# A change to a kernel

A Trainium2 kernel in raw Bass. Each change is traced through the code before it is run; then its result is given, and at the end why.

## The inputs

From the reference program:

~~~python
D_MODEL = 1024
BATCH = 1
SEQ = 256
DEPTH = 2
PLE_DIM = 256
ROPE_THETA = 500000.0
NORM_EPS = 1e-6
Q_BLOCK = 128
DA_HEADS = 4
DA_DQK = 64
DA_DV = 2 * DA_DQK
DA_ROT = DA_DQK // 4
SSD_HEADS = 8
SSD_HEADDIM = 64
SSD_DINNER = SSD_HEADS * SSD_HEADDIM
SSD_GROUPS = 2
SSD_DSTATE = 128
SSD_CONV = 4
SSD_CHUNK = 128
SSD_CONV_DIM = SSD_DINNER + 2 * SSD_GROUPS * SSD_DSTATE
GLA_HEADS = 4
GLA_DK = 64
GLA_DV = 128
GLA_GATE_RANK = 16
GLA_GATE_NORMALIZER = 16.0
GLA_CHUNK = 64
DA_WIDTH = DA_HEADS * DA_DV
GLA_WIDTH = GLA_HEADS * GLA_DV
MIX_WIDTH = DA_WIDTH + SSD_DINNER + GLA_WIDTH
D_FF = -(-8 * D_MODEL // (3 * 256)) * 256
IN_SIZES = (
    DA_HEADS * 2 * DA_DQK,
    DA_HEADS * 2 * DA_DQK,
    DA_WIDTH,
    SSD_DINNER,
    SSD_CONV_DIM,
    SSD_HEADS,
    GLA_HEADS * GLA_DK,
    GLA_HEADS * GLA_DK,
    GLA_WIDTH,
    GLA_WIDTH,
    GLA_GATE_RANK,
)
IN_COLS = sum(IN_SIZES)
IN_SPLITS = tuple(int(v) for v in np.cumsum(IN_SIZES)[:-1])
DEPTH_2 = 4
def setup_inputs(seed=0):
    out = dict(first_inputs(seed))
    for name, value in second_inputs(seed + 1).items():
        if name != "x":
            out[name + "_2"] = value
    return out
def setup_inputs(seed=0):
    import zlib
    import numpy as np
    out = dict(_drawn_inputs(seed))
    spreads = {}
    factors = {'da_q_norm': 5.793,
     'da_k_norm': 5.641,
     'da_lambda_q1': 4.074,
     'da_lambda_k2': 3.647,
     'da_sub_norm': 5.756,
     'ssd_conv_b': 2.928,
     'ssd_norm': 4.26,
     'gla_b_gate': 8.0,
     'gla_norm': 7.303,
     'ffn_norm': 3.312,
     'norm_gain_2': 7.431,
     'moba_qk_gain_2': 8.0,
     'swa_qk_gain_2': 8.0,
     'swa_sinks_2': 200.0}
    for name, (base, spread) in spreads.items():
        noise = np.random.default_rng([zlib.crc32(name.encode()), seed]).standard_normal(out[name].shape)
        drawn = base * np.exp(spread * noise) if base else spread * noise
        out[name] = __import__('jax').numpy.asarray(drawn.astype(out[name].dtype))
    for name, factor in factors.items():
        out[name] = (out[name] * factor).astype(out[name].dtype)
    return out
~~~

## The kernel

This version passes the check below. Parts that the changes do not touch are left out, as marked.

~~~python
import math
from contextlib import ExitStack
import numpy as np
import concourse.bass as bass
from concourse import mybir
F32 = mybir.dt.float32
F32R = mybir.dt.float32r
BF16 = mybir.dt.bfloat16
I32 = mybir.dt.int32
ALU = mybir.AluOpType
ACT = mybir.ActivationFunctionType
AX = mybir.AxisListType.X
P = 128
D = 1024
KT = D // P
S = 256
TT = S // P
# ... lines 18 to 28 left out
TWO_PI_PARTS = (6.28125, 0.0019340515136718750, 1.2556659146e-06)
def constants():
    p = np.arange(P)
    q = np.arange(P)
    ident = np.eye(P)
    ones = np.ones((P, P))
    halves = (p[:, None] // 64 == q[None, :] // 64) * 1.0
# ... lines 36 to 53 left out
    ang = (np.arange(S, dtype=np.float32)[None, :] * inv2[p % 32][:, None]).astype(np.float32)
    cos2, sin2 = np.cos(ang.astype(np.float64)), np.sin(ang.astype(np.float64))
    inv1 = (np.float32(500000.0) ** (-np.arange(0, 16, 2, dtype=np.float32) / np.float32(16))).astype(np.float32)
    inv = np.where(p % 64 < 16, inv1[p % 8], 0.0)[:, None]
# ... lines 58 to 60 left out
    at, cols = {}, 0
    for name, a in parts.items():
        at[name] = (cols, cols + a.shape[1])
# ... lines 64 to 86 left out
ADA_BLOCK = ADA_SLOTS * P
# ... lines 88 to 117 left out
def schedule():
    phases, at = [], {}
# ... lines 120 to 125 left out
    def split(uses):
        return {f"{k}{n}": u for n, u in enumerate(uses) for k in ("slot", "high", "unit_done")}
    def norm(split="", **more):
# ... lines 129 to 138 left out
        early = split == "att" and prior != "setup"
# ... lines 140 to 157 left out
        counts.update(high2=0, unit_done2=0)
        phase("att", counts, att=kind, n=n, next={}, **more)
    def add(**more):
        phase("add", dict(x_ready=4, tiles_done=3), **more)
    def ffn(ada, **more):
# ... lines 163 to 165 left out
        counts.update(ada_sums=n, ada_stored=n, **slots(SLOT_ADA, [n] * ADA_SLOTS))
        start = dict(at)
        phase("ffn", counts, ada=ada, start=start, att=None, **more)
        add(gate=None if more["stack"] == 1 else (more["layer"], 5), last=("down_done", 0))
# ... lines 170 to 181 left out
        add(gate=None, last=("mix_done", 0))
        norm(gain=("ffn", l), split="ffn", layer=l, stack=1)
        ffn(l, layer=l, stack=1)
# ... lines 185 to 188 left out
        kind = ("sb", "moba", "swa")[l % 3]
        norm(gain=("two", l, 0), split="att", att=kind, layer=l)
        attention(kind, 8, layer=l)
        add(gate=(l, 2), last=("unit_done3", 0))
# ... lines 193 to 196 left out
def two_stacks(nc, a, table_dram, cols, out):
    phases = schedule()
    ctx = ExitStack()
    with ctx:
        ctx.enter_context(nc.allow_non_contiguous_dma(reason="small parameters"))
        def sb(name, shape, dt=F32):
            return ctx.enter_context(nc.sbuf_tensor(name, shape, dt))
        xT = sb("xT", [P, KT, S])
        hT = sb("hT", [P, KT, S])
        sqT = sb("sqT", [P, KT, S])
        x_rows = sb("x_rows", [P, TT, D])
# ... lines 208 to 210 left out
        pcol = sb("pcol", [P, 4, P])
        cos1 = sb("cos1", [P, S])
        sin1 = sb("sin1", [P, S])
# ... lines 214 to 220 left out
        ysq = sb("ysq", [P, 512])
# ... lines 222 to 228 left out
        attm = sb("attm", [P, 2, S])
        pos_i = sb("pos_i", [P, S], I32)
# ... lines 231 to 240 left out
        const = sb("const", [P, table_dram.shape[1]])
        ada_bias = pcol[:, 2:4, :].rearrange("p n c -> p (n c)")
# ... lines 243 to 254 left out
        c_act = sb("c_act", [P, KT])
        mod = sb("mod", [P, DEPTH_2, ADA_TILES])
        mod_flat = mod[:, :, :].rearrange("p l c -> p (l c)")
# ... lines 258 to 265 stand in the diff
        nmx = sb("nmx", [P, 4])
        sums = sb("sums", [P, 4])
        esink = sb("esink", [P, 4])
# ... lines 269 to 274 stand in the diff
        dif, mt = (sqT[:, 4 * n:4 * n + 4, :].rearrange("p (t a) s -> p t (a s)", t=TT) for n in range(2))
        wexp = sb("wexp", [P, 4])
# ... lines 277 to 284 left out
        acc = ctx.enter_context(nc.psum_tensor("acc", [P, KT, S], F32))
        bank = ctx.enter_context(nc.psum_tensor("bank", [P, 4, 512], F32))
        names = sorted({k for _, at, _ in phases for k in at if not k.startswith(("slot", "extra", "high", "unit_done"))})
        sem = {k: ctx.enter_context(nc.semaphore(k)) for k in names}
        slot_full = [ctx.enter_context(nc.semaphore(f"slot_full{n}")) for n in range(N_SLOTS)]
# ... lines 290 to 307 stand in the diff
            b, e = cols[name]
            return const[:, b + lo:(e if hi is None else b + hi)]
        def B(n, lo=0, hi=512):
            return bank[:, n, lo:hi]
        def per_head(ap, n):
            return ap.unsqueeze(2).broadcast_to([ap.shape[0], ap.shape[1], n])
        def per_tile(ap, n):
            return ap.unsqueeze(1).broadcast_to([ap.shape[0], n, ap.shape[1]])
# ... lines 316 to 321 left out
        CONV_B, C_ROW, SSD_G = 96, 112, 120
        CONV_W, B_GATE, GLA_G, DA_SUB, DA_Q, DA_K, MOBA_G, SWA_G = 0, 64, 68, 70, 72, 74, 76, 78
        N_B = 80
        def qk_gains(kind, l):
            q, k = {"da": (DA_Q + l, DA_K + l), "moba": (MOBA_G, MOBA_G + 1), "swa": (SWA_G, SWA_G + 1)}[kind]
            return pcol[:, 1, q:q + 1], pcol[:, 1, k:k + 1]
        def rows(n, lo, hi):
            return prow[lo:hi, n, :]
        def over(ap, shape):
            return ap.unsqueeze(0).broadcast_to(shape)
# ... lines 332 to 345 stand in the diff
            (rows(1, DA_SUB, DA_Q), a["da_sub_norm"]),
            (rows(1, DA_Q, DA_K).rearrange("r (u d) -> r u d", u=2), twice(a["da_q_norm"], 2)),
            (rows(1, DA_K, MOBA_G).rearrange("r (u d) -> r u d", u=2), twice(a["da_k_norm"], 2)),
            (rows(1, MOBA_G, SWA_G).rearrange("r (u d) -> r u d", u=2), twice(a["moba_qk_gain_2"][0], 2)),
# ... lines 350 to 356 stand in the diff
            (skip_all[:, :, :], over(a["ssd_d"], [P, DEPTH, 8])),
            (dt_bias[:, :, :], over(a["ssd_dt_bias"], [P, DEPTH, 8])),
# ... lines 359 to 364 left out
        def _(sp):
# ... lines 366 to 369 left out
            def load(n, dst, src, uses):
                sp.wait_ge(slot_used[n], uses)
                sp.dma_start(dst, src).then_inc(slot_full[n], 16)
            def ada_unit(ada, n, col, need):
                src = a["ada_w_2"][ada][2 * P * n:2 * P * n + 2 * P, bass.ds(col, ADA_BLOCK)]
# ... lines 375 to 380 left out
            def kv_load(w, n, kv, need):
                src = unit(w, KT, D + P * (n - 1) + 64 * kv, 64)
                sp.wait_ge(slot_used[n], need)
                for half in range(2):
                    sp.dma_start(mix_slot(n)[:, :, 64 * half:64 * half + 64], src).then_inc(slot_full[n], 16)
# ... lines 386 to 401 left out
            def mix_small(l, used):
                w = a["w_in"][l]
                sp.wait_ge(consts_ready, 1)
                sp.wait_ge(slot_used[SLOT_SMALL], used[SLOT_SMALL] + 1)
                sp.dma_start(w_small[:, :, 0:16], unit(w, KT, OFF_LR, 16)).then_inc(slot_full[SLOT_SMALL], 16)
                sp.dma_start(w_small[:, :, 32:40], unit(w, KT, OFF_DT, 8)).then_inc(slot_full[SLOT_SMALL], 16)
# ... lines 408 to 410 left out
            def first_load(kind, l, n, used):
                w, _, offs = att_weights(kind, l)
                need = used.get(f"slot{n}", 0) + 1
                if kind == "swa" and n:
                    kv_load(w, n, 0, need)
                else:
                    load(n, mix_slot(n), unit(w, KT, offs[n]), need)
# ... lines 418 to 421 left out
            def first_units(stack, l, used):
                for n, w in enumerate(ffn_weights(stack, l)[0:2]):
# ... lines 424 to 429 stand in the diff
                    _, wu, _ = ffn_weights(ph["stack"], ph["layer"])
# ... lines 431 to 437 stand in the diff
                    n, l = ph["n"], ph["layer"]
                    if ph["att"] == "sb":
# ... lines 440 to 448 left out
                    else:
# ... lines 450 to 459 left out
                        early = 3 if ph["att"] == "swa" else 2
# ... lines 461 to 482 left out
                elif kind == "ffn":
                    wg, wu, wd = ffn_weights(ph["stack"], ph["layer"])
                    ada = ph["ada"]
# ... lines 486 to 510 left out
                    for lo, hi in runs([block(i)[0] for i in range(NF // 2 - 1)], 1):
                        layer, first = block(lo)
                        with sp.Fori(0, hi - lo) as j:
                            cols = [sp.snap((2 * j + b) * P + (2 * lo + 1) * P) for b in range(2)]
                            rows = [sp.snap((2 * j + b) * P + 2 * lo * P) for b in range(2)]
                            need = [sp.snap(2 * j + (2 * lo + base[n] + n % 2 + n // 4)) for n in range(6)]
                            acol = aneed = None
                            if layer is not None:
                                acol = sp.snap(j * ADA_BLOCK + first)
                                aneed = [sp.snap(j + (lo + need_n)) for need_n in a_base]
                            two_steps(cols, rows, need, layer, acol, aneed)
                    i = NF // 2 - 1
                    two_steps([(NF - 1) * P, None], [(NF - 2) * P, (NF - 1) * P],
                              [2 * i + base[n] + n % 2 + n // 4 for n in range(6)], *block(i), [i + n for n in a_base], last=True)
# ... lines 525 to 533 stand in the diff
                pe.sem_inc(slot_used[n], 1)
            def wk(n, k):
                return wslot[:, n, P * k:P * k + P]
            def three(dst, w, cols, hi, lo, start, stop):
                pe.matmul(dst, w_hi[:, w, cols], hi, start=start, stop=False, skip_group_check=True)
# ... lines 539 to 559 left out
            def clear_acc():
                for m in range(4):
                    pe.matmul(acc[:, 2 * m:2 * m + 2, :].rearrange("p m s -> p (m s)"), zero[0:1, 0:P], zero[0:1, :],
                              start=True, stop=False, skip_group_check=True)
            def keep_warm(b, n):
                for _ in range(n):
                    pe.matmul(B(b, 0, 256), C("turn"), C("cos2"), start=True, stop=True)
# ... lines 567 to 583 stand in the diff
                    for dst, part, first in tiles:
                        pe.matmul(dst, w_hi[:, part, k_cols(k)], h_hi[:, k, :], start=(first and k == 0), stop=False, skip_group_check=True)
                        pe.matmul(dst, w_lo[:, part, k_cols(k)], h_hi[:, k, :], start=False, stop=False, skip_group_check=True)
                    pe.wait_ge(sem["h_parts"], g("h_parts") - KT + k + 1)
                    for n, (dst, part, _) in enumerate(tiles):
# ... lines 589 to 600 left out
            def mix_tile(g, u, b, half):
                part = mix_unit(g, u)
# ... lines 603 to 613 left out
            def stick(ph, at):
# ... lines 615 to 658 left out
                def whole(i, prior):
# ... lines 660 to 677 left out
            def ahead(ph, at):
# ... lines 679 to 682 left out
                def project(i, n, lo=0, hi=KT):
                    if lo == 0:
                        pe.wait_ge(slot_used[n], g(f"slot{n}") + (group(i) if n else i) + 2)
                    part = n if n else query_part(att, i)
# ... lines 687 to 690 left out
                def project_v(i):
                    loads = 32 if att == "swa" else 16
                    pe.wait_ge(slot_full[2], 16 * (g("slot2") + g("extra2")) + loads * (group(i) + 1))
# ... lines 694 to 702 left out
                def norm_sums(i):
# ... lines 704 to 709 left out
                    pe.matmul(B(1, 0, width), C("halves"), sq2[:, 0:width], start=True, stop=True).then_inc(sem["qk_ss"], 1)
# ... lines 711 to 799 left out
            def mix(l, g):
                split_unit = lambda u: mix_unit(g, u)
                tile = lambda u, b, half: mix_tile(g, u, b, half)
                def wide(u, b):
                    part = split_unit(u)
                    split_unit(u + 1)
                    for t in range(TT):
                        dst = B(b, 256 * t, 256 * t + 256)
# ... lines 808 to 814 left out
                def out(u, j, y, last=False):
                    part = split_unit(u)
# ... lines 817 to 879 left out
                def gla_scores(gr):
# ... lines 881 to 896 left out
                    for c in range(3):
                        t, r = c // 2, slice(64 * (c % 2), 64 * (c % 2) + 64)
                        for hh in range(2):
                            d = slice(64 * hh, 64 * hh + 64)
                            dst = bank[d, 3, 0:P] if c == 1 else bank[d, 2, 256 + 64 * c:384 + 64 * c]
# ... lines 902 to 917 left out
                def gla_squares(gr):
                    after("gla_sq", gr + 1)
                    pe.matmul(B(2), C("ones"), ysq[:, :], start=True, stop=True).then_inc(sem["gla_ss"], 1)
# ... lines 921 to 978 left out
            for kind, at, ph in phases:
                g = lambda k: at.get(k, 0)
                if kind == "norm":
                    for k in range(KT):
                        if k % 2 == 0:
# ... lines 984 to 989 stand in the diff
                        ada_sum(ph["late"][1], ADA_STEPS - 1)
                elif kind == "att":
                    (stick if ph["att"] == "sb" else ahead)(ph, at)
                elif kind == "mix":
                    mix(ph["layer"], g)
                elif kind == "ffn":
                    ada = ph["ada"]
# ... lines 997 to 1038 left out
                    if ph["stack"] == 1:
                        pe.wait_ge(p_loaded, 16 * (ph["layer"] + 1))
# ... lines 1041 to 1051 left out
                elif kind == "ple":
# ... lines 1053 to 1077 left out
                        gate(1, k)
                    for m in range(2, KT):
# ... lines 1080 to 1096 stand in the diff
                act.activation(dst, src, ACT.Ln, scale=1.0 / n, bias=epst[:, 0:1])
                act.drain()
                return act.activation(dst, dst, ACT.Exp, scale=-0.5)
            def log_one_plus_exp(tmp, src, scale=1.0):
                act.activation(tmp, src, ACT.Abs, scale=scale)
                act.drain()
                act.activation(tmp, tmp, ACT.Exp, scale=-1.0)
                act.drain()
                return act.activation(tmp, tmp, ACT.Ln, bias=1.0)
# ... lines 1106 to 1113 stand in the diff
            def unit_loads(at, att, n, i):
                return 16 * (at.get(f"slot{n}", 0) + at.get(f"extra{n}", 0)) + (32 if att == "swa" and n == 1 else 16) * (i + 1)
            def high(n, part, loads):
                act.wait_ge(slot_full[n], loads)
                copy(w_hi[:, part, :], wslot[:, n, :]).then_inc(sem["w_high"], 1)
            def first_high(kind, n, at):
                mix_high(n, n, unit_loads(at, kind, n, 0))
            def square_pair(q, ready):
                act.wait_ge(sem["x_ready"], ready)
                act.activation(sqT[:, 2 * q:2 * q + 2, :], xT[:, 2 * q:2 * q + 2, :], ACT.Square).then_inc(sem["squares"], 1)
# ... lines 1124 to 1126 left out
            def mix_unit_high(g, u):
# ... lines 1128 to 1133 left out
                copy(w_hi[:, mix_part(u), :], wslot[:, n, :]).then_inc(sem["mix_high"], 1)
            def stick(ph, at):
                n = ph["n"]
                g = lambda k: at.get(k, 0)
                def whole(i, prior, more):
                    if i is not None:
                        act.wait_ge(unit_done[1], g("unit_done1") + i + 1)
                        copy(qk[:, :], B(0)).then_inc(sem["qk_ready"], 1)
                    if prior is not None:
# ... lines 1143 to 1146 left out
                        copy(y_hi[:, 0:256], B(3, 0, 256)).then_inc(sem["y_high"], 1)
# ... lines 1148 to 1150 left out
                    copy(v_sb[:, :, 0:P], B(1, 256, 512).rearrange("p (t d) -> p t d", t=TT)).then_inc(sem["v_copied"], 1)
# ... lines 1152 to 1170 left out
            def ahead(ph, at):
# ... lines 1172 to 1175 left out
                def square(i):
                    last, width = (1, 512) if fresh(i) else (0, 256)
                    act.wait_ge(unit_done[last], g(f"unit_done{last}") + (group(i) if fresh(i) else i) + 1)
                    act.activation(sq2[:, 0:width], B(0, 0, width), ACT.Square).then_inc(sem["qk_sq"], 1)
# ... lines 1180 to 1183 left out
                def v_copy(i):
                    v = P * (group(i) % 2)
                    act.wait_ge(slot_used[2], g("slot2") + group(i) + 2)
                    copy(v_sb[:, :, v:v + P], bank[:, 2:4, 384:512]).then_inc(sem["v_copied"], 1)
# ... lines 1188 to 1205 left out
                def y_high(i):
                    act.wait_ge(sem["y_whole"], g("y_whole") + i + 1)
                    copy(y_hi[:, 0:256], y_sb[:, 0:256]).then_inc(sem["y_high"], 1)
# ... lines 1209 to 1220 left out
                def y_first(i):
                    act.wait_ge(sem["pv_done"], g("pv_done") + i + 1)
                    if att == "da":
                        act.activation(ysq[:, 0:256], B(1, 0, 256), ACT.Square).then_inc(sem["y_sq"], 1)
                    else:
                        copy(y_hi[:, 0:256], B(1, 0, 256)).then_inc(sem["y_high"], 1)
# ... lines 1227 to 1264 left out
            def mix(g):
# ... lines 1266 to 1277 left out
                def ssd_silu(gr):
                    act.preload_act_table(ACT.Silu)
                    after("mix_done", 6 * gr + 6)
                    act.activation(z_sb[:, :, :], B(2).rearrange("p (j s) -> p j s", j=2), ACT.Silu).then_inc(sem["ssd_z"], 1)
                    after("ssd_conv", gr + 1)
                    act.activation(xbc[:, :, :], conv[:, :, :], ACT.Silu).then_inc(sem["ssd_act"], 1)
# ... lines 1284 to 1291 left out
                def ssd_square(gr):
                    after("ssd_yg", gr + 1)
                    act.activation(ysq[:, :], y_sb[:, :], ACT.Square).then_inc(sem["ssd_sq"], 1)
# ... lines 1295 to 1297 left out
                def y_high(name, gr, y):
                    after(name + "_yn", gr + 1)
                    copy(y[0], y_sb[:, :]).then_inc(sem[name + "_yh"], 1)
# ... lines 1301 to 1303 left out
                def gla_silu(gr):
                    act.preload_act_table(ACT.Silu)
                    after("mix_done", 20 + 8 * gr)
                    act.activation(silu_g[:, :, :], B(2).rearrange("p (j s) -> p j s", j=2), ACT.Silu).then_inc(sem["gla_ev"], 1)
                    act.preload_act_table_set(LN_EXP)
                def gla_square(gr):
                    after("gla_oc", gr + 1)
                    act.activation(ysq[:, :], y_sb[:, :], ACT.Square).then_inc(sem["gla_sq"], 1)
# ... lines 1312 to 1316 left out
                copy(dt_sb, bank[32:40, 3, 0:256]).then_inc(sem["mix_turned"], 1)
# ... lines 1318 to 1382 left out
            for kind, at, ph in phases:
                g = lambda k: at.get(k, 0)
                if kind == "norm":
# ... lines 1386 to 1395 stand in the diff
                    if ph["split"]:
                        gain = ph["gain"]
                        for k in range(KT):
                            if gain[0] == "two":
                                act.wait_ge(sem["h_scaled"], g("h_scaled") + k + 1)
                                c = 24 * gain[2] + k
                                ins = act.activation(h_hi[:, k, :], sqT[:, k, :], ACT.Identity, bias=mod[:, gain[1], c:c + 1])
                            else:
                                act.wait_ge(sem["h_ready"], g("h_ready") + k + 1)
# ... lines 1405 to 1425 stand in the diff
                                s = SLOT_FF + n
                                high(s, 2 * (1 - b) + n, 16 * (g(f"slot{s}") + f))
                        act.wait_ge(sem["up_done"], g("up_done") + f + 1)
                        act.activation(silu_g[:, b, :], B(b, 0, 256), ACT.Silu).then_inc(sem["silu_ready"], 1)
# ... lines 1430 to 1433 left out
                        copy(mid_hi[:, b, :], mid[:, b, :]).then_inc(sem["mid_high"], 1)
# ... lines 1435 to 1440 left out
                    if ph["stack"] == 1:
# ... lines 1442 to 1444 left out
                        copy(qk[:, :], B(2)).then_inc(sem["ple_tc"], 1)
# ... lines 1446 to 1449 left out
                elif kind == "ple":
                    act.preload_act_table(ACT.Sigmoid)
                    for q in range(4):
                        act.wait_ge(sem["x_ready"], g("x_ready") - 3 + q)
                        copy(h_hi[:, 2 * q:2 * q + 2, :], xT[:, 2 * q:2 * q + 2, :]).then_inc(sem["h_high"], 2)
# ... lines 1455 to 1457 left out
                    for m in range(KT):
# ... lines 1459 to 1461 left out
                        act.activation(silu_g[:, m % 2, :], acc[:, 2 * (m % 4) + m // 4, :], ACT.Sigmoid).then_inc(sem["ple_s"], 1)
# ... lines 1463 to 1465 left out
                            first_high(ph["att"], m - 5, ph["att_at"])
                        if m in (3, 5):
# ... lines 1468 to 1473 stand in the diff
                return dve.scalar_tensor_tensor(out=out, in0=x, scalar=scalar, in1=y, op0=op0, op1=op1)
            dve.memset(zero[:, :], 0.0)
# ... lines 1476 to 1490 stand in the diff
                   .then_inc(slot_used[n], 1)
            def first_low(n, at):
                low_of(n, n, at.get(f"high{n}", 0) + 1)
            def low(n, part, count):
                dve.wait_ge(sem["w_high"], count)
                dve.tensor_tensor(w_lo[:, part, :], wslot[:, n, :], w_hi[:, part, :], ALU.subtract).then_inc(slot_used[n], 1)
# ... lines 1497 to 1501 left out
            def stick(ph, at):
# ... lines 1503 to 1505 left out
                def end_weights(i):
# ... lines 1507 to 1510 left out
                    for hh in range(2):
                        dve.wait_ge(sem["sb_exp"], g("sb_exp") + 2 * i + hh + 1)
                        dve.tensor_tensor(pt[:, hh, :], pt[:, hh, :], C("past"), ALU.mult).then_inc(sem["pt_ready"], 1)
# ... lines 1514 to 1516 left out
                def whole(i, prior, more):
# ... lines 1518 to 1538 left out
                    for hh in range(2):
# ... lines 1540 to 1543 left out
                        dve.tensor_tensor(sm[:, hh, :], sm[:, hh, :], C("past"), ALU.mult).then_inc(sem["sb_spm"], 1)
# ... lines 1545 to 1549 left out
            def ahead(ph, at):
# ... lines 1551 to 1562 left out
                def qk_normed(i):
# ... lines 1564 to 1570 left out
                    each = lambda ap: ap.rearrange("p (a s) -> p a s", a=sides)
                    dve.tensor_tensor(each(qkc[:, 0:256 * sides]), each(qkn[:, 0:256 * sides]), per_tile(cos, sides), ALU.mult)
                def qk_turned(i):
                    sides = 2 if fresh(i) else 1
                    width = 256 * sides
                    each = lambda ap: ap.rearrange("p (a s) -> p a s", a=sides)
# ... lines 1577 to 1579 left out
                    dve.tensor_tensor(qk[:, 0:width], qk[:, 0:width], qkc[:, 0:width], ALU.add).then_inc(sem["qk_ready"], 1)
# ... lines 1581 to 1616 left out
                def y_normed(i):
                    dve.wait_ge(sem["y_rs"], g("y_rs") + i + 1)
                    stt(y_sb[:, 0:256], B(1, 0, 256), da_gain[:, l:l + 1], rs[:, :]).then_inc(sem["y_whole"], 1)
# ... lines 1620 to 1684 left out
            def mix(l, g):
# ... lines 1686 to 1726 left out
                def convolve(gr, half):
# ... lines 1728 to 1730 left out
                    for w in range(3, -1, -1):
                        for j in (2 * half, 2 * half + 1):
                            src = B(half, 256 * (j % 2), 256 * (j % 2) + 256)
# ... lines 1734 to 1798 left out
                def gla_decayed(gr):
# ... lines 1800 to 1802 left out
                    dve.tensor_tensor(qk[:, 256:512], B(0, 256, 512), sq2[:, 256:512], ALU.mult).then_inc(sem["gla_dec"], 1)
                    dve.tensor_tensor(qkc[:, 0:256], B(0, 256, 512), qkn[:, 256:512], ALU.mult).then_inc(sem["gla_kee"], 1)
# ... lines 1805 to 1892 left out
            for kind, at, ph in phases:
                g = lambda k: at.get(k, 0)
                if kind == "norm":
# ... lines 1896 to 1900 left out
                    if ph["late"]:
                        ada, start = ph["late"]
# ... lines 1903 to 1922 left out
                    if ph["late"]:
                        ada_store(start, ada, ADA_STEPS - 1)
                    if shifted and ph["split"] == "att":
# ... lines 1926 to 1935 stand in the diff
                        stt(neg_lam[:, l:l + 1], lam[:, l, 3:4], init, lam[:, l, 2:3], ALU.subtract, ALU.subtract)
                        dve.tensor_scalar(da_gain[:, l:l + 1], pcol[:, 1, DA_SUB + l:DA_SUB + l + 1], 1.0 - init, None, ALU.mult)
                    dve.tensor_scalar(a_neg[:, :, :], a_neg[:, :, :], -1.0, None, ALU.mult)
# ... lines 1939 to 1966 stand in the diff
                    mix(ph["layer"], g)
                elif kind == "add":
# ... lines 1969 to 1971 left out
                    for q in range(4):
# ... lines 1973 to 1979 left out
                        else:
                            l, part = ph["gate"]
# ... lines 1982 to 1984 left out
                        last.then_inc(sem["x_ready"], 1)
                elif kind == "ffn":
                    ada = ph["ada"]
                    def step(f, b, i, more=True, waits=True, first=False, block=True):
                        count = g("w_high") - 3
# ... lines 1990 to 1997 left out
                        if block:
                            for n in range(2 * b, 2 * b + 2):
                                ada_unit(at, ada, i, n, waits)
# ... lines 2001 to 2024 left out
                elif kind == "ple":
                    for q in range(4):
                        c = slice(2 * q, 2 * q + 2)
                        dve.wait_ge(sem["h_high"], g("h_high") + 2 * q + 2)
                        dve.tensor_tensor(h_lo[:, c, :], xT[:, c, :], h_hi[:, c, :], ALU.subtract).then_inc(sem["h_parts"], 2)
# ... lines 2030 to 2032 left out
                    for m in range(KT):
# ... lines 2034 to 2039 left out
                        if m % 2:
                            dve.drain()
                            dve.sem_inc(sem["x_ready"], 1)
                        if m + 5 < KT:
# ... lines 2044 to 2054 stand in the diff
ffn_w_down_2 sb_w_in_2 sb_w_out_2 moba_w_in_2 moba_qk_gain_2 moba_w_out_2 swa_w_in_2 swa_qk_gain_2 swa_sinks_2
swa_w_out_2""".split()
def kernel(**inputs):
# ... lines 2058 to 2067 left out
    table, cols = constants()
    table_dram = nc.inline_tensor(table, "table").ap()
# ... lines 2070 to 2073 left out
~~~

## The check

Each version is built for the chip and then run in the instruction-level simulator with its race detector on. The run must end, and the outputs must be finite and agree with the reference within bounds. A version can fail by a data race, a semaphore race, a deadlock, NaN or inf, wrong values, a read of memory that it has not written, or a refusal by the build. The simulator fills memory that was never written with NaN and refuses most reads of bytes that still belong to an earlier tile.

## Change 1, to the kernel above

~~~diff
--- before.py
+++ after.py
@@ -258,8 +258,7 @@
         mod_gain = sb("mod_gain", [P, DEPTH_2, 2, KT])
         sq2, rs2, qkn, qkc, qk = (head_work[:, n, :] for n in range(5))
         lb = head_work[:, 0:2, 0:384]
-        ang, turns = qk[:, 0:256], qk[:, 256:512]
-        ang2 = qkc[:, 0:256]
+        ang = qk[:, 0:256]
         ce, xdt = qk, qkc.rearrange("p (t h d) -> p t h d", t=TT, h=4)
         prow = sq2[:, :].rearrange("p (n c) -> p n c", n=4)
         mx = sb("mx", [P, 4])
@@ -269,6 +268,7 @@
         rinv = sb("rinv", [P, 4])
         sink_now = sb("sink_now", [P, 2])
         ada_part, ada_rows = qkc, ysq
+        whole = ysq
         conv, xbc = (x_rows[:, n, :].rearrange("p (j s) -> p j s", j=4) for n in range(2))
         dts = wsmall[:, 1, 128:256].rearrange("p (n c) -> p n c", n=8)
         w_small = wsmall[:, 0:2, :].rearrange("p a c -> p (a c)")[:, 0:48 * KT].rearrange("p (k c) -> p k c", k=KT)
@@ -290,18 +290,23 @@
         slot_used = [ctx.enter_context(nc.semaphore(f"slot_used{n}")) for n in range(N_SLOTS)]
         slot_high = [ctx.enter_context(nc.semaphore(f"slot_high{n}")) for n in range(4)]
         unit_done = [ctx.enter_context(nc.semaphore(f"unit_done{n}")) for n in range(4)]
-        loaded = ctx.enter_context(nc.semaphore("loaded"))
+        gains_loaded = ctx.enter_context(nc.semaphore("gains_loaded"))
+        rows_loaded = ctx.enter_context(nc.semaphore("rows_loaded"))
+        small_loaded = ctx.enter_context(nc.semaphore("small_loaded"))
+        angles_loaded = ctx.enter_context(nc.semaphore("angles_loaded"))
+        table_loaded = ctx.enter_context(nc.semaphore("table_loaded"))
         x_loaded = ctx.enter_context(nc.semaphore("x_loaded"))
         p_loaded = ctx.enter_context(nc.semaphore("p_loaded"))
         consts_ready = ctx.enter_context(nc.semaphore("consts_ready"))
         params_turned = ctx.enter_context(nc.semaphore("params_turned"))
-        params_ready = ctx.enter_context(nc.semaphore("params_ready"))
         x_turned = ctx.enter_context(nc.semaphore("x_turned"))
         rows_ready = ctx.enter_context(nc.semaphore("rows_ready"))
         small_ready = ctx.enter_context(nc.semaphore("small_ready"))
         small_exp = ctx.enter_context(nc.semaphore("small_exp"))
         cact_ready = ctx.enter_context(nc.semaphore("cact_ready"))
         rope_ready = ctx.enter_context(nc.semaphore("rope_ready"))
+        gains_turned = ctx.enter_context(nc.semaphore("gains_turned"))
+        rows_copied = ctx.enter_context(nc.semaphore("rows_copied"))
         reduced = ctx.enter_context(nc.semaphore("reduced"))
         stored = ctx.enter_context(nc.semaphore("stored"))
         def C(name, lo=0, hi=None):
@@ -332,14 +337,21 @@
         def twice(ap, rows_n):
             return ap.unsqueeze(1).broadcast_to([rows_n, 2, 64])
         tiles = "l (t p) -> (l t) p"
-        loads = [
+        first_cols = cols["halves"][0]
+        inv_col = cols["inv"][0]
+        angle_loads = [
             (pos_i[:, :], a["positions"][0:1, :].broadcast_to([P, S])),
+            (const[:, inv_col:inv_col + 1], table_dram[:, inv_col:inv_col + 1]),
+        ]
+        gain_loads = [
             (rows(0, 0, 16), a["attn_norm"].rearrange(tiles, p=P)),
             (rows(0, 16, 32), a["ffn_norm"].rearrange(tiles, p=P)),
             (rows(0, 32, 96), a["norm_gain_2"].rearrange("l n (t p) -> (l n t) p", p=P)),
             (rows(0, CONV_B, C_ROW), a["ssd_conv_b"].rearrange(tiles, p=P)),
             (rows(0, C_ROW, SSD_G), a["c_2"].rearrange(tiles, p=P)),
             (rows(0, SSD_G, P), a["ssd_norm"].rearrange(tiles, p=P)),
+        ]
+        row_loads = [
             (rows(1, CONV_W, B_GATE), a["ssd_conv_w"].rearrange("l w (t p) -> (l w t) p", p=P)),
             (rows(1, B_GATE, GLA_G), a["gla_b_gate"].rearrange(tiles, p=P)),
             (rows(1, GLA_G, DA_SUB), a["gla_norm"]),
@@ -350,7 +362,8 @@
             (rows(1, SWA_G, N_B).rearrange("r (u d) -> r u d", u=2), twice(a["swa_qk_gain_2"][0], 2)),
         ] + [
             (rows(2 + n, 0, 96), a["ada_b_2"][2 * n:2 * n + 2].rearrange(tiles, p=P)) for n in range(2)
-        ] + [
+        ]
+        small_loads = [
             (lam_in[:, :, n, :], over(a[name], [P, DEPTH, 64]))
             for n, name in enumerate(("da_lambda_q1", "da_lambda_k1", "da_lambda_q2", "da_lambda_k2"))
         ] + [
@@ -424,6 +437,8 @@
                     load(SLOT_FF + n, mix_slot(SLOT_FF + n), unit(w, KT, 0), used[n] + 1)
             def third_unit(stack, l, used):
                 load(0, mix_slot(0), unit(ffn_weights(stack, l)[0], KT, P), used + 1)
+            for dst, src in angle_loads:
+                sp.dma_start(dst, src).then_inc(angles_loaded, 16)
             for kind, at, ph in phases:
                 u = [at.get(f"slot{n}", 0) for n in range(N_SLOTS)]
                 if kind == "norm" and ph["split"] == "ffn":
@@ -431,7 +446,17 @@
                     load(1, mix_slot(1), unit(wu, KT, P), u[1] + 1)
                 if kind == "norm" and ph["split"] == "att":
                     w, _, offs = att_weights(ph["att"], ph["layer"])
-                    for n in range(2 if ph["early"] and not ph["squared"] else 0, 3):
+                    if not ph["early"]:
+                        for n in range(2):
+                            first_load(ph["att"], ph["layer"], n, at)
+                        for dst, src in row_loads:
+                            sp.dma_start(dst, src).then_inc(rows_loaded, 16)
+                        sp.dma_start(const[:, first_cols:inv_col], table_dram[:, first_cols:inv_col]).then_inc(table_loaded, 16)
+                        first_load(ph["att"], ph["layer"], 2, at)
+                        for dst, src in small_loads:
+                            sp.dma_start(dst, src).then_inc(small_loaded, 16)
+                        continue
+                    for n in range(0 if ph["squared"] else 2, 3):
                         first_load(ph["att"], ph["layer"], n, at)
                 elif kind == "att":
                     w, wo, offs = att_weights(ph["att"], ph["layer"])
@@ -525,9 +550,11 @@
                 elif kind == "ple":
                     for m in range(KT):
                         ple_unit(m, ph["layer"], at)
-            sp.wait_ge(rows_ready, 1)
-            sp.dma_start(out[0].rearrange("(t p) d -> p t d", p=P), x_rows[:, :, :]).then_inc(stored, 16)
-            sp.wait_ge(stored, 16)
+            for q in range(4):
+                c = slice(2 * P * q, 2 * P * q + 2 * P)
+                sp.wait_ge(rows_ready, q + 1)
+                sp.dma_start(out[0][:, c].rearrange("(t p) d -> p t d", p=P), x_rows[:, :, c]).then_inc(stored, 16)
+            sp.wait_ge(stored, 16 * 4)
         @block.tensor
         def _(pe):
             for n in range(N_SLOTS):
@@ -567,17 +594,21 @@
             def tile_added(mm, m, last):
                 if last and m in (1, 3, 5):
                     mm.then_inc(sem["tiles_done"], 1)
+            ident = C("ident")
+            def turn_rows(b, n, count):
+                return pe.transpose(B(b, P * n, P * n + count), prow[0:count, n, :],
+                                    const[0:count, cols["ident"][0]:cols["ident"][0] + count])
             pe.wait_ge(consts_ready, 1)
+            for _ in range(5):
+                pe.matmul(B(1, 0, 256), attm[:, 0, 0:P], attm[:, 1, :], start=True, stop=True)
             pe.wait_ge(x_loaded, 32)
-            ident = C("ident")
-            for m in range(KT):
-                for t in range(TT):
-                    mm = pe.transpose(acc[:, m, P * t:P * t + P], x_rows[:, t, P * m:P * m + P], ident)
-            mm.then_inc(x_turned, 1)
-            pe.wait_ge(loaded, 16 * len(loads))
-            for n, rows in enumerate((P, N_B, 96, 96)):
-                mm = pe.transpose(B(2, P * n, P * n + rows), prow[0:rows, n, :], const[0:rows, cols["ident"][0]:cols["ident"][0] + rows])
-            mm.then_inc(params_turned, 1)
+            for q in range(4):
+                for m in (2 * q, 2 * q + 1):
+                    for t in range(TT):
+                        mm = pe.transpose(acc[:, m, P * t:P * t + P], x_rows[:, t, P * m:P * m + P], ident)
+                mm.then_inc(x_turned, 1)
+            pe.wait_ge(gains_loaded, 16 * len(gain_loads))
+            turn_rows(3, 0, P).then_inc(gains_turned, 1)
             def first_tiles(g, tiles):
                 for k in range(KT):
                     pe.wait_ge(sem["h_high"], g("h_high") - KT + k + 1)
@@ -984,6 +1015,13 @@
                             pe.wait_ge(sem["squares"], g("squares") + k // 2 + 1)
                         mm = pe.matmul(B(0, 0, 256), C("ones"), sqT[:, k, :], start=(k == 0), stop=(k == KT - 1))
                     mm.then_inc(sem["sumsq"], 1)
+                    if ph["split"] == "att" and not ph["early"]:
+                        pe.wait_ge(rows_loaded, 16 * len(row_loads))
+                        for n, count in ((1, N_B), (2, 96), (3, 96)):
+                            mm = turn_rows(2, n, count)
+                        mm.then_inc(params_turned, 1)
+                        pe.wait_ge(table_loaded, 16)
+                        pe.wait_ge(sem["x_ready"], g("x_ready"))
                     clear_acc()
                     keep_warm(1, 4)
                     if ph["late"]:
@@ -1080,17 +1118,19 @@
                         for k in range(KT):
                             gate(m, k)
                 elif kind == "store":
-                    pe.wait_ge(sem["x_ready"], g("x_ready"))
-                    for t in range(TT):
-                        for m in range(KT):
-                            mm = pe.transpose(acc[:, 4 * t + m // 2, P * (m % 2):P * (m % 2) + P], xT[:, m, P * t:P * t + P], ident)
-                    mm.then_inc(x_turned, 1)
+                    for q in range(4):
+                        pe.wait_ge(sem["x_ready"], g("x_ready") - 3 + q)
+                        for t in range(TT):
+                            for m in range(2):
+                                c = 2 * P * t + P * m
+                                mm = pe.transpose(B(q, c, c + P), xT[:, 2 * q + m, P * t:P * t + P], ident)
+                        mm.then_inc(x_turned, 1)
         @block.scalar
         def _(act):
+            act.dma_start(const[:, 0:first_cols], table_dram[:, 0:first_cols]).then_inc(x_loaded, 16)
             act.dma_start(x_rows[:, :, :], a["x"][0].rearrange("(t p) d -> p t d", p=P)).then_inc(x_loaded, 16)
-            act.dma_start(const[:, :], table_dram).then_inc(x_loaded, 16)
-            for dst, src in loads:
-                act.dma_start(dst, src).then_inc(loaded, 16)
+            for dst, src in gain_loads:
+                act.dma_start(dst, src).then_inc(gains_loaded, 16)
             def copy(dst, src):
                 return act.activation(dst, src, ACT.Copy)
             def inverse_root(dst, src, n):
@@ -1106,8 +1146,6 @@
             def load_p(l):
                 act.dma_start(p_rows[:, :, :], a["p"][l, 0].rearrange("(t p) d -> p t d", p=P)).then_inc(p_loaded, 16)
             LN_EXP = "natural_log_exp_and_others"
-            act.wait_ge(x_turned, 1)
-            load_p(0)
             def mix_high(n, part, loads):
                 act.wait_ge(slot_full[n], loads)
                 copy(w_hi[:, part, :], wslot[:, n, :]).then_inc(slot_high[n], 1)
@@ -1386,10 +1424,13 @@
                     act.preload_act_table_set(LN_EXP)
                     if ph["split"] == "att" and not ph["early"]:
                         first_high(ph["att"], 0, at)
+                        for q in range(4):
+                            act.wait_ge(x_turned, q + 1)
+                            act.activation(sqT[:, 2 * q:2 * q + 2, :], acc[:, 2 * q:2 * q + 2, :], ACT.Square).then_inc(sem["squares"], 1)
                         first_high(ph["att"], 1, at)
                     if ph["split"] == "ffn":
                         high(1, 3, 16 * (g("slot1") + g("extra1") + 1))
-                    for q in range(0 if ph["squared"] else 4):
+                    for q in range(4 if ph["early"] and not ph["squared"] or ph["split"] == "ffn" else 0):
                         square_pair(q, g("x_ready") - 3 + q)
                     act.wait_ge(sem["sumsq"], g("sumsq") + 1)
                     inverse_root(rs[:, :], B(0, 0, 256), D).then_inc(sem["rstd"], 1)
@@ -1405,21 +1446,24 @@
                                 ins = copy(h_hi[:, k, :], hT[:, k, :])
                             ins.then_inc(sem["h_high"], 1)
                 elif kind == "setup_2":
+                    act.preload_act_table(ACT.Sin)
+                    act.wait_ge(rope_ready, 1)
+                    act.activation(sin1[:, :], qkc[:, 0:256], ACT.Sin)
+                    act.activation(cos1[:, :], qkc[:, 256:512], ACT.Sin).then_inc(rope_ready, 1)
+                    act.preload_act_table_set(LN_EXP)
                     act.wait_ge(small_ready, 1)
                     act.activation(lam[:, :, 2:4], lam[:, :, 0:2], ACT.Exp)
                     act.activation(a_neg[:, :, :], a_log[:, :, :], ACT.Exp).then_inc(small_exp, 1)
-                    act.wait_ge(rope_ready, 1)
-                    act.activation(sin1[:, :], turns[:, :], ACT.Sin)
-                    act.activation(cos1[:, :], ang2[:, :], ACT.Sin).then_inc(rope_ready, 1)
-                    act.wait_ge(params_ready, 1)
-                    act.activation(c_act[:, :], pcol[:, 0, C_ROW:SSD_G], ACT.Silu).then_inc(cact_ready, 1)
-                    act.preload_act_table_set(LN_EXP)
+                    load_p(0)
                 elif kind == "att":
                     (stick if ph["att"] == "sb" else ahead)(ph, at)
                 elif kind == "mix":
                     mix(g)
                 elif kind == "ffn":
                     act.preload_act_table(ACT.Silu)
+                    if ph["ada"] == 0:
+                        act.wait_ge(rows_copied, 1)
+                        act.activation(c_act[:, :], pcol[:, 0, C_ROW:SSD_G], ACT.Silu).then_inc(cact_ready, 1)
                     def step(f, b, more=True, first=False):
                         if more and not first:
                             for n in range(2):
@@ -1468,6 +1512,10 @@
                             square_pair(m // 2 - 1, g("x_ready") + m // 2)
                     for q in (2, 3):
                         square_pair(q, g("x_ready") + q + 1)
+                elif kind == "store":
+                    for q in range(4):
+                        act.wait_ge(x_turned, 4 + q + 1)
+                        copy(x_rows[:, :, 2 * P * q:2 * P * q + 2 * P], B(q).rearrange("p (t c) -> p t c", t=TT)).then_inc(rows_ready, 1)
         @block.vector
         def _(dve):
             def stt(out, x, scalar, y, op0=ALU.mult, op1=ALU.mult):
@@ -1476,15 +1524,35 @@
             dve.memset(wsmall[:, 0:2, :], 0.0)
             dve.memset(epst[:, :], EPS)
             dve.memset(attm[:, :, :], 0.0).then_inc(consts_ready, 1)
-            dve.wait_ge(x_turned, 1)
+            dve.wait_ge(angles_loaded, 32)
+            dve.tensor_copy(ang[:, :], pos_i[:, :])
+            dve.drain()
+            dve.tensor_scalar(ang[:, :], ang[:, :], C("inv"), None, ALU.mult)
+            dve.drain()
+            for n in range(2):
+                dve.tensor_scalar(whole[:, 256 * n:256 * n + 256], ang[:, :], 0.5 / math.pi, 0.25 * n, ALU.mult, ALU.add)
+            dve.drain()
+            dve.tensor_scalar(whole[:, :], whole[:, :], 12582912.0, None, ALU.add)
+            dve.drain()
+            dve.tensor_scalar(whole[:, :], whole[:, :], -12582912.0, None, ALU.add)
+            dve.drain()
             for q in range(4):
+                dve.wait_ge(x_turned, q + 1)
                 dve.tensor_copy(xT[:, 2 * q:2 * q + 2, :], acc[:, 2 * q:2 * q + 2, :]).then_inc(sem["x_ready"], 1)
-            dve.wait_ge(params_turned, 1)
-            for n, r in enumerate((P, N_B, 96, 96)):
-                dst = pcol[:, n, 0:r] if n < 3 else ada_bias[:, 96:96 + r]
-                last = dve.tensor_copy(dst, B(2, P * n, P * n + r))
-            last.then_inc(params_ready, 1)
+            dve.wait_ge(gains_turned, 1)
+            dve.tensor_copy(pcol[:, 0, :], B(3, 0, P))
             dve.drain()
+            def turns_rest():
+                each = lambda ap: ap.rearrange("p (a s) -> p a s", a=2)
+                stt(each(qkc[:, :]), each(whole[:, :]), -TWO_PI_PARTS[0], per_tile(ang[:, :], 2), ALU.mult, ALU.add)
+                for part in TWO_PI_PARTS[1:]:
+                    dve.drain()
+                    stt(qkc[:, :], whole[:, :], -part, qkc[:, :], ALU.mult, ALU.add)
+                dve.drain()
+                for n in range(2):
+                    dve.tensor_scalar(qkc[:, 256 * n:256 * n + 256], qkc[:, 256 * n:256 * n + 256], 0.5 * math.pi * n, 3.1415925, ALU.add, ALU.min)
+                dve.drain()
+                dve.tensor_scalar(qkc[:, :], qkc[:, :], -3.1415925, None, ALU.max).then_inc(rope_ready, 1)
             def low_of(n, part, count):
                 dve.wait_ge(slot_high[n], count)
                 dve.tensor_tensor(w_lo[:, part, :], wslot[:, n, :], w_hi[:, part, :], ALU.subtract)\
@@ -1926,10 +1994,18 @@
                         for k in range(KT):
                             dve.tensor_scalar(hT[:, k, :], sqT[:, k, :], shift(k), None, ALU.add).then_inc(sem["h_ready"], 1)
                 elif kind == "setup_2":
-                    dve.wait_ge(loaded, 16 * len(loads))
+                    dve.wait_ge(params_turned, 1)
+                    for n, r in ((1, N_B), (2, 96), (3, 96)):
+                        dst = pcol[:, n, 0:r] if n < 3 else ada_bias[:, 96:96 + r]
+                        last = dve.tensor_copy(dst, B(2, P * n, P * n + r))
+                    last.then_inc(rows_copied, 1)
+                    dve.wait_ge(small_loaded, 16 * len(small_loads))
+                    dve.wait_ge(table_loaded, 16)
                     dve.tensor_tensor(lam_tmp[:, :, :, :], lam_in[:, :, 0::2, :], lam_in[:, :, 1::2, :], ALU.mult)
                     dve.drain()
                     dve.tensor_reduce(lam[:, :, 0:2], lam_tmp[:, :, :, :], AX, ALU.add).then_inc(small_ready, 1)
+                    turns_rest()
+                    dve.wait_ge(rope_ready, 2)
                     dve.wait_ge(small_exp, 1)
                     for l in range(DEPTH):
                         init = 0.8 - 0.6 * math.exp(-0.3 * l)
@@ -1939,28 +2015,6 @@
                     for half in range(2):
                         r = slice(64 * half, 64 * half + 64)
                         dve.tensor_copy(skip[r, :, :], skip_all[r, :, half::2])
-                    dve.tensor_copy(ang[:, :], pos_i[:, :])
-                    dve.drain()
-                    dve.tensor_scalar(ang[:, :], ang[:, :], C("inv"), None, ALU.mult)
-                    dve.drain()
-                    for quarter, dst in ((0.0, turns), (0.25, ang2)):
-                        whole = ysq[:, 0:256]
-                        dve.tensor_scalar(whole, ang[:, :], 0.5 / math.pi, quarter, ALU.mult, ALU.add)
-                        dve.drain()
-                        dve.tensor_scalar(whole, whole, 12582912.0, None, ALU.add)
-                        dve.drain()
-                        dve.tensor_scalar(whole, whole, -12582912.0, None, ALU.add)
-                        dve.drain()
-                        stt(dst[:, :], whole, -TWO_PI_PARTS[0], ang[:, :], ALU.mult, ALU.add)
-                        for part in TWO_PI_PARTS[1:]:
-                            dve.drain()
-                            stt(dst[:, :], whole, -part, dst[:, :], ALU.mult, ALU.add)
-                        dve.drain()
-                        dve.tensor_scalar(dst[:, :], dst[:, :], 2 * math.pi * quarter, 3.1415925, ALU.add, ALU.min)
-                        dve.drain()
-                        last = dve.tensor_scalar(dst[:, :], dst[:, :], -3.1415925, None, ALU.max)
-                    last.then_inc(rope_ready, 1)
-                    dve.wait_ge(rope_ready, 2)
                 elif kind == "att":
                     (stick if ph["att"] == "sb" else ahead)(ph, at)
                 elif kind == "mix":
@@ -2044,11 +2098,6 @@
                             ple_low(m + 5)
                         if m >= 6:
                             first_low(m - 6, ph["att_at"])
-                elif kind == "store":
-                    dve.wait_ge(x_turned, 2)
-                    for t in range(TT):
-                        last = dve.tensor_copy(x_rows[:, t, :], acc[:, 4 * t:4 * t + 4, :].rearrange("p m s -> p (m s)"))
-                    last.then_inc(rows_ready, 1)
 _INS = """x p positions attn_norm w_in da_q_norm da_k_norm da_lambda_q1 da_lambda_k1 da_lambda_q2 da_lambda_k2
 da_sub_norm ssd_conv_w ssd_conv_b ssd_dt_bias ssd_a_log ssd_d ssd_norm gla_w_gate2 gla_b_gate gla_norm w_out ffn_norm
 w_ffn_gate w_ffn_up w_ffn_down ple_w_proj ple_w_gate c_2 ada_w_2 ada_b_2 norm_gain_2 ffn_w_gate_2 ffn_w_up_2
~~~

### Trace

1. The hunks, in order.
 - Names: `turns` and `ang2` go; `ang = qk[:, 0:256]`; `whole = ysq`.
 - Semaphores: `loaded` becomes five load semaphores; `params_ready` goes; `gains_turned` and `rows_copied` arrive.
 - Load lists: angles, gains, rows, small.
 - SP: angle loads first; first att norm issues rows, table rest and small; output leaves in four quarters.
 - PE: five warm-up matmuls into bank 1; x transposed with `x_turned` per quarter; gains turned into B(3), other rows into B(2) inside the first norm; store goes through B(0..3).
 - ACT: loads reordered, `load_p(0)` moved, first Squares read `acc`, c_act moved to the first ffn, store copies added.
 - DVE: angle reduction split in two, row copies moved to setup_2, store copies removed.

2. Who loads each byte of `const`? ACT loads 0:first_cols, SP loads inv_col alone and first_cols:inv_col. PE uses "ident" and "ones" after `x_loaded` 32 (two DMAs). The rest is read by PE and DVE after `table_loaded` 16. DVE reads "inv" after `angles_loaded` 32. That covers the table if "inv" is its last part; the `parts` lines are left out.

3. Do the load counts add up? Each wait is 16 times the length of its own list, and only full totals are awaited. gain_loads fill prow n=0, row_loads n=1..3, so the two engines' DMAs touch disjoint bytes. `sq2`, which holds prow, is next written by ACT's `square` after `unit_done`, a PE increment later in PE order than the transposes. Closed.

4. Are the warm-up operands written? `attm` is cleared with `.then_inc(consts_ready, 1)`, and PE waits for it. Both slices are finite zeros, and B(1,0,256) is 1 KiB in one bank. Legal.

5. Can `continue` or the new ranges lose a load? First norm: units 0, 1, 2 are loaded. Early and squared: range(0,3); early and not squared: range(2,3), as before. ACT squares: early and not squared gives 4, "ffn" gives 4, the first norm does its own four. Every printed norm call has split "att" or "ffn". Counts of `squares` stay 4 per unsquared norm.

6. The angle work: DVE writes `ang`, then `whole` for 0 and 0.25 turns, drains between dependent operations, and finishes in `turns_rest` into qkc. The offset 0.5*pi*n equals the old 2*pi*quarter. `rope_ready`: DVE raises it to 1, ACT waits 1, ACT raises it to 2, DVE waits 2. `small_ready` is incremented before `turns_rest`, so ACT's later wait meets it. No cycle, and the values agree.

7. c_act: ACT waits `rows_copied` 1 in the first ffn, incremented in setup_2 after pcol[:,0] was copied earlier on the same queue. No wait on `cact_ready` is printed; its semaphore is still incremented once.

8. Store, q=0: PE waits x_ready g-3, turns four 128x128 blocks into bank 0 and raises `x_turned` to 5; ACT waits 4+0+1=5, copies to x_rows columns 0:256, and raises `rows_ready` to 1; SP waits 1. q=3: 8, columns 768:1024, `rows_ready` 4. `stored` is awaited at 64. Each quarter is its own bank, so PE writing bank q+1 does not touch the bank ACT reads. Closed.

9. The initial turn. `acc` is [P,8,256] fp32, 1 KiB per m, so quarter q (m=2q, 2q+1) is exactly bank q of `acc`. PE writing quarter q+1 stays off the bank of quarter q. For q=0 PE raises `x_turned` to 1. ACT then has `act.wait_ge(x_turned, q + 1)` and Square from `acc[:, 2 * q:2 * q + 2, :]`. DVE has `dve.wait_ge(x_turned, q + 1)` and `dve.tensor_copy(xT..., acc[:, 2 * q:2 * q + 2, :])`.

10. Does anything order those two reads? ACT increments `squares`, on which DVE does not wait before its copy. DVE increments `x_ready`, on which ACT's new loop does not wait; the old path, `square_pair`, waited for `x_ready` and read xT in SBUF. ACT's preceding `first_high` waits only for slot_full[0], and DVE's preceding work waits only for `angles_loaded`. So for q=0, 2 (a middle trip) and 3 the same bank in all four quadrants is open to both engines at once. The Trainium skill's PSUM page states that ScalarE and VectorE on one bank and quadrant at the same time raise PSUM_COLLISION, reads against reads included. Nothing in the diff closes this.

11. Does PE overwrite `acc` too soon? clear_acc comes after `squares` reached four (k=6 waits for the fourth) and after `pe.wait_ge(sem["x_ready"], g("x_ready"))`, the fourth copy. Both readers are done. Closed.

12. B(2) after the moved copies: PE turns rows 1..3 into columns 128:208, 256:352, 384:480 of bank 2, and DVE reads them only in setup_2, after its norm work. PE's later waits for `h_high` and `h_parts` are met by norm-phase work that precedes those reads. The V projection's output is `bank[:, 2:4, 384:512]`, which overlaps 384:480. Its printed wait is on slot_full[2], a load. Is there another wait on DVE first? Lines 694 to 702 and the order inside `ahead` are left out, so this stays possible, not shown.

13. B(3,0,128): DVE copies gains after `gains_turned` and before its norm work, so `h_parts` covers that read. The sumsq in B(0) and keep_warm in B(1) have no DVE reader pending. `load_p(0)` now follows ACT's four `x_turned` waits, later than the old one. Both close.

14. Weighing: values, counts and semaphores hold, and no deadlock shows. The open places are both PSUM accesses: the ACT and DVE reads of one `acc` bank, unordered on every schedule, and the possible overlap in bank 2. The doubt is whether the detector counts two reads of a bank as a conflict. The forecast is an unordered bank access, with a pass not far behind.

Verdict before the run: it fails with a data race (chance of passing: 43 in 100).

### Result

The version failed with a data race.

~~~text
PsumBankConflict: PSUM bank conflict (core 0): Activation READ(acc) and the earlier DVE READ(acc) both use PSUM bank 0, partitions 0-31, and nothing orders them: the earlier instruction is DVE instruction #11 and engine Activation is only synchronized with DVE instructions through #4.
Prior Instruction I-13071 : DVE TensorCopy wait:S[x_turned]>=1 out=[dt.float32@xT_set:[[2048, 128], [1, 512]]] in=[dt.float32@acc_set:[[2048, 128], [1, 512]]]  update:S[x_ready]++1
Current Instruction I-10758 : ACT Activation wait:S[x_turned]>=1 out=[dt.float32@sqT_set:[[2048, 128], [1, 512]]] in=[dt.float32@acc_set:[[2048, 128], [1, 512]], 0, 1, 0] func=ActivationFunctionType.Square  update:S[squares]++1
~~~

## Trying a fix

Step 10 found it: I-10758, ACT's Square, and I-13071, DVE's copy (#11), both wait only for `x_turned` 1 and read `acc` bank 0. Waiting for `x_ready` orders each pair. Step 12's possible bank 2 overlap is likely the same slip; PE now waits for `rows_copied`.

~~~diff
--- before.py
+++ after.py
@@ -1028,4 +1028,5 @@
                         ada_sum(ph["late"][1], ADA_STEPS - 1)
                 elif kind == "att":
+                    pe.wait_ge(rows_copied, 1)
                     (stick if ph["att"] == "sb" else ahead)(ph, at)
                 elif kind == "mix":
@@ -1426,5 +1427,5 @@
                         first_high(ph["att"], 0, at)
                         for q in range(4):
-                            act.wait_ge(x_turned, q + 1)
+                            act.wait_ge(sem["x_ready"], g("x_ready") - 3 + q)
                             act.activation(sqT[:, 2 * q:2 * q + 2, :], acc[:, 2 * q:2 * q + 2, :], ACT.Square).then_inc(sem["squares"], 1)
                         first_high(ph["att"], 1, at)
~~~

ACT reads bank q only after DVE has copied it, and DVE's next copy uses another bank. DVE's copies need no `squares`, so no cycle arises. `rows_copied` is raised before DVE's attention work and in setup_2 waits only for `params_turned`, which PE raises earlier. The count rests on `g("x_ready")` being 4 in the first norm, likely from the existing waits. Hidden faults in moved loads or aliases that are left out remain the main risk. Chance of passing: 77 in 100.

The patched version passed the check.

The run confirms that the patched version passes the check; it was not run on a chip. The wait for `x_ready` cures the reported conflict and keeps Square reading `acc`, but gives up the overlap of the two reads of one quarter. The wait for `rows_copied` is a guess at left-out lines: no message called for it and no run tested it alone. It stands before every attention phase although the semaphore is raised once, and it is more than the message, which names `acc` alone, needs.

## Why change 1 failed

The PSUM page of the Trainium skill gives the deciding rule: two engines must not use one bank and quadrant at once, reads against reads included.

The kernel before change 1 squared x through `square_pair`, which waits for `x_ready` and reads `xT` in SBUF, so of ACT and DVE only DVE read `acc` there.

A chip would likely be harmed: the page measures a ScalarE read with a VectorE read raising the error and mostly returning wrong data.

The trace in hindsight. The forecast was right. Steps 9 and 10 decided it, and they hold. Step 14's doubt, whether two reads count as a conflict, is settled by the message: they do.

Step 3's account of the next writer of `sq2`, step 2's condition that "inv" is last, and step 12 rest on left-out lines. The possible overlap in bank 2, columns 384:480, stays unproven: the failing run reported `acc` alone, and the patched version adds an order there, so its pass does not tell whether that order was missing.

To carry over. When a change lets a second engine take its input straight from PSUM instead of from the SBUF copy, check that its read is ordered against every other engine's access to the same bank and quadrant, the copying engine's read included, since two reads conflict too.
